# A change to a kernel

A Trainium2 kernel in Tile. Each change is traced through the code before it is run; then its result is given, and at the end why.

## The inputs

From the reference program:

~~~python
D_MODEL = 1024
BATCH = 1
SEQ = 2048
DEPTH = 1
CHUNK = 64
D_SSM = D_MODEL // 2
SSM_GROUP = 16
N_SSM_GROUPS = D_SSM // SSM_GROUP
SSM_STATE = 64
D_RWKV = D_MODEL // 2
RWKV_HEAD = 64
N_RWKV_HEADS = D_RWKV // RWKV_HEAD
DECAY_LORA = 64
AAA_LORA = 64
GATE_LORA = 128
D_RWKV_IN = 3 * D_RWKV + GATE_LORA + DECAY_LORA + AAA_LORA
D_IN = D_SSM + D_RWKV_IN + 2 * D_MODEL
D_FF = 4 * D_MODEL
RMS_EPS = 1e-6
GN_EPS = 64e-5
L2_EPS = 1e-12
MIN_NEG_REAL = -1e-4
kernel_name = "hybrid_s5_rwkv7_gated_block"
_first_inputs = setup_inputs
_narrow_inputs = setup_inputs
~~~

The reference program's inputs, by name, type and shape:

~~~text
x: float32 [1, 2048, 1024]
norm1_g: float32 [1, 1024]
w_in: float32 [1, 1024, 4352]
lam_re: float32 [1, 32, 64]
lam_im: float32 [1, 32, 64]
log_dt: float32 [1, 32]
b_re: float32 [1, 32, 64, 16]
b_im: float32 [1, 32, 64, 16]
c_re: float32 [1, 32, 16, 64]
c_im: float32 [1, 32, 16, 64]
d_skip: float32 [1, 512]
w_glu: float32 [1, 512, 512]
b_glu: float32 [1, 512]
mu_rwkv: float32 [1, 1792]
w0: float32 [1, 512]
w2: float32 [1, 64, 512]
a0: float32 [1, 512]
a2: float32 [1, 64, 512]
g2: float32 [1, 128, 512]
k_k: float32 [1, 512]
k_a: float32 [1, 512]
r_k: float32 [1, 8, 64]
lnx_g: float32 [1, 512]
lnx_b: float32 [1, 512]
w_branch: float32 [1, 1024, 1024]
w_out: float32 [1, 1024, 1024]
norm2_g: float32 [1, 1024]
w_ff1: float32 [1, 1024, 4096]
w_ff2: float32 [1, 4096, 1024]
norm_f_g: float32 [1024]
~~~

## The kernel

This version passes the check below. Parts that the changes do not touch are left out, as marked.

~~~python
import math
from contextlib import ExitStack
import numpy as np
import concourse.bass as bass
import concourse.tile as tile
from concourse import mybir
from concourse._compat import with_exitstack
F32 = mybir.dt.float32
F32R = mybir.dt.float32r
U32 = mybir.dt.uint32
I32 = mybir.dt.int32
ACTF = mybir.ActivationFunctionType
ALU = mybir.AluOpType
PSUM = bass.MemoryType.PSUM
DRAM = bass.MemoryType.DRAM
S = 2048
# ... lines 17 to 21 left out
VEC = ["norm1_g", "mu_rwkv", "norm2_g", "b_glu", "w0", "a0", "k_k", "k_a", "r_k", "lnx_g", "lnx_b"]
# ... lines 23 to 28 left out
NVEC = _o
# ... lines 30 to 59 left out
    for _ in main:
        for _ in range(ratio):
# ... lines 62 to 65 left out
        for _ in g:
            pass
def robin(*gens):
    gens = [g for g in gens if g is not None]
    live = [g for g in gens if not getattr(g, "side", False)]
# ... lines 71 to 76 left out
class Side:
    side = True
# ... lines 79 to 94 left out
def mm3(nc, ps, wh, wl, xh, xl, start, stop):
    nc.tensor.matmul(ps, wh, xl, start=start, stop=False)
    nc.tensor.matmul(ps, wl, xh, start=False, stop=False)
    nc.tensor.matmul(ps, wh, xh, start=False, stop=stop)
class Net:
    pass
# ... lines 101 to 111 left out
def rms_scale(nc, pool, K, xt, name, sq):
    ss = pool.tile([128, 1], F32, tag="ss", name=f"ss{name}", bufs=2)
    nc.scalar.activation(sq, xt, ACTF.Square, accum_out=ss)
    rs = pool.tile([128, 1], F32, tag="rs", name=f"rs{name}", bufs=2)
    nc.gpsimd.tensor_scalar(rs, ss, 1.0 / DM, 1e-6, op0=ALU.mult, op1=ALU.add)
    rq = pool.tile([128, 1], F32, tag="rq", name=f"rq{name}", bufs=2)
    nc.gpsimd.tensor_tensor(rq, rs, K.mhalf, op=ALU.pow)
    return rq
def s5_prep(nc, io, pool, R):
# ... lines 121 to 128 left out
    V = nc.vector
    lr, li = t16("lr"), st[:, 16:32]
    V.tensor_scalar(lr, st[:, 0:16], -1e-4, None, op0=ALU.min)
    dt = t16("dt")
    MAGIC = 12582912.0
    en, er, ep, ex = t16("en"), t16("er"), t16("ep"), t16("ex")
    ei = [pool.tile([128, 16], I32, name=f"ei{i}") for i in range(2)]
    LN2 = split_const(math.log(2.0), 3)
    def exp16(out, x):
        V.tensor_scalar(ex, x, -200.0, 200.0, op0=ALU.max, op1=ALU.min)
        V.tensor_scalar(en, ex, 1.0 / math.log(2.0), None, op0=ALU.mult)
        V.tensor_scalar(en, en, MAGIC, None, op0=ALU.add)
        V.tensor_scalar(en, en, MAGIC, None, op0=ALU.subtract)
        V.scalar_tensor_tensor(er, en, -LN2[0], ex, op0=ALU.mult, op1=ALU.add)
        for part in LN2[1:]:
            V.scalar_tensor_tensor(er, en, -part, er, op0=ALU.mult, op1=ALU.add)
        V.tensor_scalar(ep, er, 1.0 / 40320, None, op0=ALU.mult)
        for k in range(7, 0, -1):
            V.scalar_tensor_tensor(ep, ep, 1.0 / math.factorial(k), er, op0=ALU.add, op1=ALU.mult)
        V.tensor_scalar(ep, ep, 1.0, None, op0=ALU.add)
        V.tensor_scalar(ex, en, -126.0, 127.0, op0=ALU.max, op1=ALU.min)
        V.tensor_tensor(en, en, ex, op=ALU.subtract)
        V.tensor_scalar(en, en, -126.0, 127.0, op0=ALU.max, op1=ALU.min)
        for i, a in enumerate((ex, en)):
            V.tensor_scalar(a, a, 127.0, None, op0=ALU.add)
# ... lines 154 to 158 left out
    V.tensor_tensor(al, lr, dt, op=ALU.mult)
    V.tensor_tensor(th, li, dt, op=ALU.mult)
    exp16(mag, al)
    kq, r0 = t16("kq"), t16("r0")
    V.tensor_scalar(kq, th, 1.0 / (2.0 * math.pi), None, op0=ALU.mult)
    V.tensor_scalar(kq, kq, MAGIC, None, op0=ALU.add)
    V.tensor_scalar(kq, kq, MAGIC, None, op0=ALU.subtract)
    cur = th
    for part in split_const(2.0 * math.pi, 4):
        V.scalar_tensor_tensor(r0, kq, -part, cur, op0=ALU.mult, op1=ALU.add)
        cur = r0
    V.tensor_scalar(r0, r0, math.pi, -math.pi, op0=ALU.min, op1=ALU.max)
    ra, sn, cs = t16("ra"), t16("sn"), t16("cs")
    V.scalar_tensor_tensor(ra, r0, -1.0, r0, op0=ALU.mult, op1=ALU.max)
    V.tensor_scalar(ra, ra, -1.0, math.pi / 2, op0=ALU.mult, op1=ALU.add)
    nc.scalar.activation(sn, r0, ACTF.Sin)
    nc.scalar.activation(cs, ra, ACTF.Sin)
    yield
    PW = pool.tile([128, 2, 9, 16], F32, name="PW")
    PR = pool.tile([128, 2, 9, 16], F32, name="PR")
    A8 = pool.tile([128, 2, 12, 16], F32, name="A8")
    NI = pool.tile([128, 2, 12, 16], F32, name="NI")
    V.tensor_tensor(PW[:, 0, 1, :], mag, cs, op=ALU.mult)
# ... lines 182 to 185 left out
    def cmul(orr, oi, ar, ai, br, bi):
        V.tensor_tensor(c1, ai, bi, op=ALU.mult)
        V.tensor_tensor(c2, ai, br, op=ALU.mult)
        V.tensor_tensor(orr, ar, br, op=ALU.mult)
        V.tensor_tensor(oi, ar, bi, op=ALU.mult)
        V.tensor_tensor(orr, orr, c1, op=ALU.subtract)
        V.tensor_tensor(oi, oi, c2, op=ALU.add)
# ... lines 193 to 195 left out
    for k in range(9):
        nc.gpsimd.tensor_copy(PR[:, :, k, :], PW[:, :, 8 - k, :])
# ... lines 198 to 205 left out
    V.tensor_tensor(den, lr, lr, op=ALU.mult)
    V.tensor_tensor(c1, li, li, op=ALU.mult)
    V.tensor_tensor(den, den, c1, op=ALU.add)
    V.reciprocal(den, den)
    V.tensor_scalar(xm1, PW[:, 0, 1, :], 1.0, None, op0=ALU.subtract)
    V.tensor_tensor(c1, xm1, lr, op=ALU.mult)
    V.tensor_tensor(c2, PW[:, 1, 1, :], li, op=ALU.mult)
    V.tensor_tensor(c1, c1, c2, op=ALU.add)
    V.tensor_tensor(qr, c1, den, op=ALU.mult)
    V.tensor_tensor(c1, PW[:, 1, 1, :], lr, op=ALU.mult)
    V.tensor_tensor(c2, xm1, li, op=ALU.mult)
    V.tensor_tensor(c1, c1, c2, op=ALU.subtract)
    V.tensor_tensor(qi, c1, den, op=ALU.mult)
    R.PW, R.PR, R.A8, R.NI, R.qr, R.qi = PW, PR, A8, NI, qr, qi
def s5_stream(tc, nc, K, io, R, u_d, z_d, pool, ps):
    NP = 2
    V = nc.vector
    def pin(f):
        return lambda *a, **k: tc.keep_in_program_order(f(*a, **k))
    PW, PR, A8, NI, qr, qi = R.PW, R.PR, R.A8, R.NI, R.qr, R.qi
    bc = pool.tile([128, 4, 16, 16], F32, name="bc")
    nc.sync.dma_start(bc, io["bc"])
    bb = pool.tile([128, 2, 16, 16], F32, name="bb")
    t256 = pool.tile([128, 16, 16], F32, tag="tg", name="t256")
    qrb = qr.unsqueeze(2).to_broadcast([128, 16, 16])
    qib = qi.unsqueeze(2).to_broadcast([128, 16, 16])
    V.tensor_tensor(bb[:, 0], bc[:, 0], qrb, op=ALU.mult)
    V.tensor_tensor(t256, bc[:, 1], qib, op=ALU.mult)
    V.tensor_tensor(bb[:, 0], bb[:, 0], t256, op=ALU.subtract)
    V.tensor_tensor(bb[:, 1], bc[:, 1], qrb, op=ALU.mult)
    V.tensor_tensor(t256, bc[:, 0], qib, op=ALU.mult)
# ... lines 237 to 256 stand in the diff
        tg = pool.tile([128, NP, 8, 16], F32, tag="tg", name=f"tg{q}")
        shp = [128, NP, 8, 16]
        def pw(a, i, lo):
# ... lines 260 to 279 stand in the diff
            F0[:, 1].rearrange("p g t m -> p (g t m)"), F0[:, 1].rearrange("p g t m -> p (g t m)"), -1.0,
            tg.rearrange("p g t m -> p (g t m)"), op0=ALU.mult, op1=ALU.subtract)
        yield
        pe = s5ps(f"pE{q}")
        for ri in range(2):
# ... lines 285 to 310 stand in the diff
        m1 = pool.tile([128, 2, NP, 32], F32, tag="m1", name=f"m1{q}")
        m2 = pool.tile([128, 2, NP, 32], F32, tag="m2", name=f"m2{q}")
        def step(dst, src, k, n):
            shp = [128, 2, NP, n]
            d1, d2 = m1[:, :, :, 0:n], m2[:, :, :, 0:n]
            V.tensor_tensor(d1, src, A8[:, 0:1, k, p0:p0 + NP].unsqueeze(3).to_broadcast(shp), op=ALU.mult)
            V.tensor_tensor(d2, src[:, ::-1], NI[:, :, k, p0:p0 + NP].unsqueeze(3).to_broadcast(shp), op=ALU.mult)
            V.tensor_tensor(d1, d1, d2, op=ALU.add)
# ... lines 319 to 330 stand in the diff
            f2 = pool.tile([128, 2, 31, 7], F32, tag="f2", name=f"f2{q}_{g}")
            car = XB[:, :, g, 0:31, 7:8]
# ... lines 333 to 361 stand in the diff
        psm = st.enter_context(tc.tile_pool(name="a_psm", bufs=4, space=PSUM, reuse_waits="tile"))
        pss = st.enter_context(tc.tile_pool(name="a_pss", bufs=4, space=PSUM, reuse_waits="tile"))
        HH, HL = [], []
        def open_half(i):
            for n, H in (("hh", HH), ("hl", HL)):
                hpool = st.enter_context(tc.tile_pool(name=f"a_{n}{i}", bufs=1, reuse_waits="tile"))
                H.append(hpool.tile([128, NK, S // 2], F32R, name=f"{n}{i}"))
        g1 = K.vec("norm1_g")
        rp = st.enter_context(tc.tile_pool(name="a_r", bufs=1, reuse_waits="tile"))
        R = Net()
        open_half(0)
        with ExitStack() as s2:
            xp, np_, up = (s2.enter_context(tc.tile_pool(name=n, bufs=1, side="right", reuse_waits="tile"))
                           for n in ("a_x", "a_n", "a_u"))
            wu = []
            def norm_window(w, xq=None):
# ... lines 378 to 388 left out
                for k in range(NK):
# ... lines 390 to 394 left out
                    nc.scalar.activation(hh, pt, ACTF.Copy, scale=g1[:, k:k + 1])
                    nc.vector.scalar_tensor_tensor(hl, pt, g1[:, k:k + 1], hh, op0=ALU.mult, op1=ALU.subtract)
                    if k % 2:
                        yield
            def u_window(w):
                o = 512 * (w % 2)
                for m in range(4):
                    pu = psm.tile([128, 512], F32, tag="mm", name=f"u{w}_{m}")
                    for k in range(NK):
                        mm3(nc, pu, wu[0][:, m, k], wu[1][:, m, k], HH[w // 2][:, k, o:o + 512],
# ... lines 405 to 408 left out
                    nc.scalar.copy(us.rearrange("p t c -> p c t"), pu.rearrange("p (c t) -> p c t", t=8))
                    nc.scalar.dma_start(u_d[128 * m:128 * m + 128, :, 64 * w:64 * w + 64], us)
                    yield
            def wu_load(xq):
# ... lines 413 to 415 left out
                for m in range(4):
# ... lines 417 to 419 left out
                    for ks in (slice(0, 4), slice(4, 8)):
                        nc.gpsimd.tensor_tensor(wul[:, m, ks], wr[:, ks], wuh[:, m, ks], op=ALU.subtract)
                    yield
            with tc.tile_pool(name="a_x8", bufs=1, reuse_waits="tile") as x8:
# ... lines 424 to 430 left out
        lp = st.enter_context(tc.tile_pool(name="a_l", bufs=1, reuse_waits="tile"))
        wp = st.enter_context(tc.tile_pool(name="a_w", bufs=2, reuse_waits="tile"))
        mu = K.vec("mu_rwkv")
        om = wp.tile([128, 14], F32, name="om", bufs=1)
        nc.vector.tensor_scalar(om, mu, -1.0, 1.0, op0=ALU.mult, op1=ALU.add)
        def load(m):
            wr = wp.tile([128, NK, 128], F32, tag="wr", name=f"wr{m}", bufs=1)
            nc.sync.dma_start(wr, io["win"][m])
            wh = wp.tile([128, NK, 128], F32R, tag="wh", name=f"wh{m}")
            wl = wp.tile([128, NK, 128], F32R, tag="wl", name=f"wl{m}")
            nc.scalar.copy(wh, wr)
            nc.gpsimd.tensor_tensor(wl, wr, wh, op=ALU.subtract)
            return wh, wl
        def dense():
            late = Late()
            nxt = first
            side = []
            for mi, m in enumerate(order):
# ... lines 449 to 451 left out
                last = None
                if m % 3 == 0 and m < 16:
                    w = m // 3 - 2
                    o = 512 * (w % 2)
                    for j, H in enumerate((HH, HL)):
                        tc.keep_in_program_order(
                            nc.sync.dma_start(h_d[j, w], H[w // 2][:, :, o:o + 512].bitcast(F32)))
                i = m - 4
                for w in range(NW):
                    pp = psm.tile([128, 512], F32, tag="mm", name=f"p{m}_{w}")
                    o = 512 * (w % 2)
                    for k in range(NK):
                        mm3(nc, pp, wh[:, k], wl[:, k], HH[w // 2][:, k, o:o + 512], HL[w // 2][:, k, o:o + 512],
# ... lines 465 to 471 stand in the diff
                    nc.vector.scalar_tensor_tensor(sg[:, 1:512], pp[:, 0:511], mu[:, i:i + 1], sg[:, 1:512],
                                                   op0=ALU.mult, op1=ALU.add)
                    if w:
                        nc.vector.scalar_tensor_tensor(sg[:, 0:1], last, mu[:, i:i + 1], sg[:, 0:1],
                                                       op0=ALU.mult, op1=ALU.add)
                    if w < NW - 1:
                        last = wp.tile([128, 1], F32, tag="lc", name=f"lc{m}_{w}")
                        nc.vector.tensor_copy(last, pp[:, 511:512])
                    if m == 17:
                        side.extend(low_rank(w, sg))
                    else:
                        if m == 16:
                            nc.scalar.activation(sg, sg, ACTF.Sigmoid)
                        late.put(lambda i=i, w=w, sg=sg: nc.sync.dma_start(
                            pm_d[128 * i:128 * i + 128, 512 * w:512 * w + 512], sg))
                    yield
            late.flush()
        def low_rank(w, sg):
            xh = lp.tile([128, 512], F32R, tag="xh", name=f"xh{w}")
            xl = lp.tile([128, 512], F32R, tag="xl", name=f"xl{w}")
# ... lines 492 to 507 stand in the diff
        nc.sync.dma_start(lrr, io["lora"])
        lrh = lp.tile([128, 512], F32R, name="lrh")
        lrl = lp.tile([128, 512], F32R, name="lrl")
        nc.scalar.copy(lrh, lrr)
        nc.gpsimd.tensor_tensor(lrl, lrr, lrh, op=ALU.subtract)
        weave(dense(), s5_stream(tc, nc, K, io, R, u_d, z_d, sp, pss), ratio=2)
def phase_b(tc, nc, K, io, pm_d, ob_d, h_d, gt_d, inv_d):
    V, A, P, T = nc.vector, nc.scalar, nc.gpsimd, nc.tensor
    NS = S // 128
    with ExitStack() as st:
        gt = st.enter_context(tc.tile_pool(name="b_t", bufs=1, side="right", reuse_waits="tile"))
        gw = st.enter_context(tc.tile_pool(name="b_w", bufs=1, side="right", reuse_waits="tile"))
        cp = st.enter_context(tc.tile_pool(name="b_c", bufs=1, side="right", reuse_waits="tile"))
        ep = st.enter_context(tc.tile_pool(name="b_e", bufs=1, reuse_waits="tile"))
        xp = st.enter_context(tc.tile_pool(name="b_x", bufs=3, reuse_waits="tile"))
        ip = st.enter_context(tc.tile_pool(name="b_i", bufs=1, reuse_waits="tile"))
        psd = st.enter_context(tc.tile_pool(name="b_pd", bufs=2, space=PSUM, reuse_waits="tile"))
        psg = st.enter_context(tc.tile_pool(name="b_pg", bufs=2, space=PSUM, reuse_waits="tile"))
        psi = st.enter_context(tc.tile_pool(name="b_pi", bufs=2, space=PSUM, reuse_waits="tile"))
# ... lines 527 to 535 left out
        A.copy(bor, bo)
# ... lines 537 to 542 left out
        k_k, k_a, r_k = (K.vec(n) for n in ("k_k", "k_a", "r_k"))
        lg, lb = K.vec("lnx_g"), K.vec("lnx_b")
        ika = cp.tile([128, 4], F32, name="ika")
        V.tensor_scalar(ika, k_a, -1.0, 1.0, op0=ALU.mult, op1=ALU.add)
# ... lines 547 to 552 left out
        SB = [cp.tile([128, 4, 128], F32, name=f"SB{i}") for i in range(2)]
        for t in SB:
            P.memset(t, 0.0)
        def gps(n):
            return psg.tile([128, 512], F32, tag="g", name=n)
        D = [dict() for _ in range(NS)]
        def load(s):
            d = D[s]
            for i, n in enumerate(("rm", "km", "vm")):
                d[n] = xp.tile([128, 4, 128], F32, tag=n, name=f"{n}{s}", bufs=3 if n == "vm" else 2)
                nc.sync.dma_start(d[n], pm_d[512 * i:512 * i + 512, 128 * s:128 * s + 128].rearrange(
                    "(h p) t -> p h t", p=128))
            d["sgx"] = xp.tile([128, 128], F32, tag="sgx", name=f"sgx{s}", bufs=4)
            nc.sync.dma_start(d["sgx"], pm_d[1536:1664, 128 * s:128 * s + 128])
            for i, n in enumerate(("sig", "aa")):
                d[n] = xp.tile([128, 4, 128], F32, tag=n, name=f"{n}{s}", bufs=2)
                nc.sync.dma_start(d[n], pm_d[1664 + 512 * i:2176 + 512 * i, 128 * s:128 * s + 128].rearrange(
# ... lines 570 to 575 stand in the diff
                load(0)
            if s + 1 < NS:
                load(s + 1)
            rm, km, vm, sig, aa = (d[n] for n in ("rm", "km", "vm", "sig", "aa"))
            def tmp(n):
                return ep.tile([128, 4, 128], F32, tag=n, name=f"{n}{s}")
            kr = tmp("kr")
            V.tensor_tensor(kr, km, k_k.unsqueeze(2).to_broadcast([128, 4, 128]), op=ALU.mult)
            yield
            BK = xp.tile([128, 4, 4, 64], F32, tag="BK", name=f"BK{s}", bufs=2)
            d["BK"] = BK
            kt, bt = BK[:, :, 0::3, :], BK[:, :, 1:3, :]
            sq = tmp("sq")
            A.activation(fl(sq), fl(kr), ACTF.Square)
# ... lines 590 to 592 left out
            V.tensor_tensor_scan(fl(e1), rst, fl(sig), 0.0, op0=ALU.mult, op1=ALU.add)
# ... lines 594 to 597 left out
            for c in range(2):
                V.tensor_tensor(ev[:, :, c, :], ev[:, :, c, :],
                                cmid[:, :, 2 * s + c:2 * s + c + 1].to_broadcast([128, 4, 64]), op=ALU.subtract)
            P.tensor_copy(eend[:, :, 2 * s + 1:2 * s + 3], ev[:, :, :, 63])
            P.tensor_tensor(sig, e1, sig, op=ALU.subtract)
            ga = gam[:, :, 2 * s:2 * s + 2]
            P.tensor_tensor(ga, eend[:, :, 2 * s:2 * s + 2], cm, op=ALU.add)
            yield
            e3 = tmp("e3")
            A.activation(fl(e3), fl(e1), ACTF.Exp, scale=KAPPA)
            A.activation(fl(e1), fl(e1), ACTF.Exp, scale=-KAPPA)
            for h in range(4):
                kf = ep.tile([128, 128], F32, tag=f"kf{h}", name=f"kf{s}_{h}")
                P.tensor_scalar(kf, aa[:, h], k_a[:, h:h + 1], ika[:, h:h + 1], op0=ALU.mult, op1=ALU.add)
# ... lines 612 to 614 left out
            A.activation(fl(sig), fl(sig), ACTF.Exp, scale=-KAPPA)
            A.activation(ga, ga, ACTF.Exp, scale=-KAPPA)
            AR = xp.tile([128, 4, 2, 128], F32, tag="AR", name=f"AR{s}", bufs=2)
            d["AR"] = AR
            V.tensor_tensor(AR[:, :, 1, :], rm, e1, op=ALU.mult)
            np_ = gps(f"n{s}")
            xh = ep.tile([128, 512], F32R, tag="xh", name=f"xh{s}")
            xl = ep.tile([128, 512], F32R, tag="xl", name=f"xl{s}")
            A.copy(xh, fl(sq))
            P.tensor_tensor(xl, fl(sq), xh, op=ALU.subtract)
            yield
            T.matmul(np_, bor, xl, start=True, stop=False)
            T.matmul(np_, bor, xh, start=False, stop=True)
# ... lines 628 to 633 left out
            V.scalar_tensor_tensor(AR[:, :, 0, :], sq, 1e24, sig, op0=ALU.min, op1=ALU.mult)
            AG = xp.tile([128, 2, 4, 2, 64], F32, tag="AG", name=f"AG{s}", bufs=2)
            d["AG"] = AG
            for c in range(2):
                P.tensor_tensor(AG[:, c], AR[:, :, :, 64 * c:64 * c + 64],
# ... lines 639 to 645 left out
            bp = gps(f"bo{s}")
            T.matmul(bp, bo, fl(rm), start=True, stop=True)
            P.tensor_tensor(kt, km.rearrange("p h (c t) -> p h c t", c=2), e3.rearrange("p h (c t) -> p h c t", c=2),
                            op=ALU.mult)
            bv = xp.tile([128, 4, 128], F32, tag="bv", name=f"bv{s}", bufs=3)
            V.tensor_tensor(fl(bv), bp, fl(vm), op=ALU.mult)
            d["bv"] = bv
            yield
        def halves(c):
            return slice(64 * c, 64 * c + 64), slice(64 - 64 * c, 128 - 64 * c)
        def quarters(c):
            return slice(64 - 64 * c, 96 - 64 * c), slice(96 - 64 * c, 128 - 64 * c)
        def inv(s):
            d = D[s]
            AR, BK, vm = d["AR"], d["BK"], d["vm"]
            VU = ip.tile([128, 2, 512], F32, tag="VU", name=f"VU{s}", bufs=2)
            KB = ip.tile([128, 2, 512], F32, tag="KB", name=f"KB{s}", bufs=2)
            TM = [ip.tile([128, 4, 2, 2, 64], F32, tag=f"TM{c}", name=f"TM{c}_{s}", bufs=2) for c in range(2)]
# ... lines 664 to 676 stand in the diff
                for b in range(4):
                    rr = slice(64 - 64 * c + 16 * b, 80 - 64 * c + 16 * b)
                    nc.sync.dma_start(
                        inv_d[s, 0].rearrange("(h q) (i t) -> q i h t", q=8, i=16)[4 * c + b],
                        TM[c][rr, :, :, 0, 16 * b:16 * b + 16].rearrange("p h e t -> p (h e) t"))
            NC = ip.tile([64, 16, 16], F32, tag="NC", name=f"NC{s}", bufs=2)
            nc.sync.dma_start(NC.rearrange("p i t -> p (i t)"), inv_d[s, 0])
            Y = ip.tile([128, 8, 64], F32, tag="Y", name=f"Y{s}", bufs=2)
            X = ip.tile([128, 8, 64], F32, tag="X", name=f"X{s}", bufs=1)
            d.update(Y=Y, X=X)
            P.memset(Y, 0.0)
            YC = ip.tile([64, 16, 16], F32, tag="YC", name=f"YC{s}", bufs=2)
            P.tensor_copy(YC, i16[0:64])
            vp = gps(f"vt{s}")
            for h in range(4):
                T.matmul(vp[:, 128 * h:128 * h + 128], vm[:, h], cent, start=True, stop=True)
            for c in range(2):
                vc = slice(64 * c, 64 * c + 64)
                A.copy(VU[vc, c, :], vp[vc, :])
            yield
            yt = ip.tile([64, 64], F32, tag="yt", name=f"yt{s}")
            for k in range(15, 0, -1):
# ... lines 699 to 702 left out
                V.tensor_tensor(YC[:, 0:k, k:16], YC[:, 0:k, k:16], tv, op=ALU.add)
                if k % 5 == 0:
                    yield
            nc.sync.dma_start(inv_d[s, 1], YC.rearrange("p i t -> p (i t)"))
            for c in range(2):
                for b in range(4):
                    rr = slice(64 - 64 * c + 16 * b, 80 - 64 * c + 16 * b)
                    nc.sync.dma_start(
                        Y[rr, :, 16 * b:16 * b + 16],
                        inv_d[s, 1].rearrange("(h q) (i t) -> q i h t", q=8, i=16)[4 * c + b])
            V.transpose(X.rearrange("p h t -> p (h t)"), Y.rearrange("p h t -> p (h t)"))
            for _ in range(2):
                yield
            for c in range(2):
                kp = gps(f"kb{s}_{c}")
                for h in range(4):
                    T.transpose(kp[:, 128 * h:128 * h + 128], BK[:, h, 2 * c:2 * c + 2, :].rearrange("p a t -> p (a t)"),
# ... lines 720 to 730 stand in the diff
            for _ in levels(s):
                for _ in range(3):
                    yield
        def levels(s):
# ... lines 735 to 753 stand in the diff
            Ps = ip.tile([128, 8, 32], F32, tag="Pt", name=f"Ps{s}_32", bufs=2)
            for h in range(8):
                for c in range(2):
                    lo, hi = quarters(c)
                    T.matmul(pp[hi, 32 * h:32 * h + 32], TM[c][lo, h // 2, h % 2, 0, 32:64], X[lo, h, 0:32],
                             start=True, stop=True)
            for c in range(2):
                hi = quarters(c)[1]
                A.copy(Ps[hi].rearrange("p h t -> p (h t)"), pp[hi, 0:256])
            yield
            dp = psi.tile([128, 512], F32, tag="i", name=f"D{s}_32")
            for h in range(8):
                for c in range(2):
                    lo, hi = quarters(c)
                    T.matmul(dp[lo, 32 * h:32 * h + 32], Ps[hi, h, :], Y[hi, h, 32:64], start=True, stop=True)
            for c in range(2):
                lo = quarters(c)[0]
                A.copy(Y[lo, :, 32:64], dp[lo, 0:256].rearrange("p (h t) -> p h t", h=8))
        def chain(s):
            d = D[s]
            AG, VU, KB, TM, Y, MV = d["AG"], d["VU"], d["KB"], d["TM"], d["Y"], d["MV"]
            yp = psy.tile([128, 512], F32, tag="y", name=f"y{s}")
            for c in range(2):
                n = 2 * s + c
                tc_, uc = halves(c)
                S0, S1 = SB[n % 2], SB[(n + 1) % 2]
                if n < 2 * NS - 1:
                    SG = ip.tile([128, 4, 64], F32, tag="SG", name=f"SG{n}", bufs=1)
                    for e in range(2):
                        er = slice(64 * e, 64 * e + 64)
                        P.tensor_tensor(SG[er], S0[er, :, er], gam[er, :, n:n + 1].to_broadcast([64, 4, 64]), op=ALU.mult)
                rp = psc.tile([128, 512], F32, tag="c", name=f"R{n}")
                for h in range(4):
                    T.matmul(rp[uc, 128 * h:128 * h + 128], AG[:, c, h, 0], S0[:, h, :], start=True, stop=True)
                R = ip.tile([128, 512], F32, tag="R", name=f"Rs{n}", bufs=2)
                V.tensor_tensor(R[uc, :], rp[uc, :], MV[uc, :], op=ALU.add)
                yield
                up = psc.tile([128, 512], F32, tag="c", name=f"U{n}")
                for h in range(8):
                    T.matmul(up[uc, 64 * h:64 * h + 64], Y[uc, h, :], R[uc, 64 * h:64 * h + 64],
                             start=True, stop=True)
                A.copy(VU[uc, c, :], up[uc, :])
                yield
                if n < 2 * NS - 1:
                    sp = psc.tile([128, 512], F32, tag="c", name=f"S{n}")
                    for h in range(4):
                        for e in range(2):
                            o = 128 * h + 64 * e
                            T.matmul(sp[64 * e:64 * e + 64, 64 * h:64 * h + 64], KB[:, c, o:o + 64],
                                     VU[:, c, o:o + 64], start=True, stop=True)
                for h in range(4):
                    for e in range(2):
                        er = slice(64 * e, 64 * e + 64)
                        o = 128 * h + 64 * e
                        yo = yp[er, 128 * h + 64 * c:128 * h + 64 * c + 64]
                        T.matmul(yo, S0[:, h, er], AG[:, c, h, 1], start=True, stop=False)
                        T.matmul(yo, VU[:, c, o:o + 64], TM[c][:, h, e, 1, :], start=False, stop=True)
                if n < 2 * NS - 1:
                    for e in range(2):
                        er = slice(64 * e, 64 * e + 64)
                        V.tensor_tensor(S1[er, :, er], SG[er], sp[er, 0:256].rearrange("p (h t) -> p h t", h=4),
                                        op=ALU.add)
                yield
            ys = ip.tile([128, 512], F32, tag="ys", name=f"ys{s}", bufs=2)
            A.copy(ys, yp)
            y2 = ip.tile([128, 512], F32, tag="y2", name=f"y2{s}")
            A.activation(y2, yp, ACTF.Square)
            yield
            vp = gps(f"var{s}")
            T.matmul(vp, bo64, y2, start=True, stop=True)
            A.activation(y2, vp, ACTF.Sqrt, bias=geps)
# ... lines 825 to 829 left out
            gp = gps(f"gt{s}")
            for h in range(4):
                T.matmul(gp[:, 128 * h:128 * h + 128], g2[:, 128 * h:128 * h + 128], d["sgx"], start=True, stop=True)
            bv = d["bv"]
            for h in range(4):
                hs = slice(128 * h, 128 * h + 128)
                V.tensor_scalar(ys[:, hs], ys[:, hs], lg[:, h:h + 1], lb[:, h:h + 1], op0=ALU.mult, op1=ALU.add)
            P.tensor_tensor(ys, ys, fl(bv), op=ALU.add)
# ... lines 838 to 841 left out
        def gates():
            late = Late()
            def loadw(m):
# ... lines 845 to 849 left out
                A.copy(wh, wr)
                P.tensor_tensor(wl, wr, wh, op=ALU.subtract)
                return wh, wl
            nxt = loadw(0)
            for w in range(NW):
                hs = []
                for k in range(NK):
# ... lines 857 to 861 left out
                    hs.append(r)
                for _ in range(5):
                    yield
                for m in range(16):
# ... lines 866 to 869 left out
                    pp = psd.tile([128, 512], F32, tag="d", name=f"gp{j}")
                    for k in range(NK):
                        mm3(nc, pp, wh[:, k], wl[:, k], hs[k][0], hs[k][1], k == 0, k == NK - 1)
                        if k % 2 and k < NK - 1:
                            yield
                    sg = gt.tile([128, 512], F32, tag="sg", name=f"gs{j}", bufs=2)
                    A.copy(sg, pp)
                    late.put(lambda m=m, w=w, sg=sg: nc.sync.dma_start(
                        gt_d[128 * m:128 * m + 128, 512 * w:512 * w + 512], sg))
# ... lines 879 to 885 left out
        for _ in gg:
            pass
def phase_c(tc, nc, K, io, z_d, oa_d, ob_d, gt_d, x1_d):
    V, A, P, T = nc.vector, nc.scalar, nc.gpsimd, nc.tensor
    with ExitStack() as st:
        psm = [st.enter_context(tc.tile_pool(name=f"c_m{i}", bufs=4, space=PSUM, reuse_waits="tile")) for i in range(2)]
        turn = [0]
        wp = st.enter_context(tc.tile_pool(name="c_w", bufs=1, reuse_waits="tile"))
        wbh = wp.tile([128, 8, NK, 128], F32R, name="wbh")
        wbl = wp.tile([128, 8, NK, 128], F32R, name="wbl")
        def bank(n, i=None):
# ... lines 897 to 899 left out
            return psm[i].tile([128, 512], F32, tag="m", name=n)
        def load_wbr():
            for f in range(8):
                wr = wp.tile([128, NK, 128], F32, tag="wr", name=f"wbr{f}", bufs=2)
                nc.sync.dma_start(wr, io["wbr"][f])
                A.copy(wbh[:, f], wr)
                P.tensor_tensor(wbl[:, f], wr, wbh[:, f], op=ALU.subtract)
                yield
        op = st.enter_context(tc.tile_pool(name="c_o", bufs=1, side="right", reuse_waits="tile"))
        def loado(w):
            r = []
            ts = slice(512 * w, 512 * w + 512)
            for i, src in enumerate((oa_d, ob_d)):
# ... lines 913 to 916 left out
        def splito(w, r):
# ... lines 918 to 920 left out
            for k in range(8):
                A.copy(oh[:, k], r[k // 4][:, k % 4])
                V.tensor_tensor(ol[:, k], r[k // 4][:, k % 4], oh[:, k], op=ALU.subtract)
                yield
        cur = []
        with ExitStack() as s2:
            gp = s2.enter_context(tc.tile_pool(name="c_g", bufs=2, reuse_waits="tile"))
            gq = s2.enter_context(tc.tile_pool(name="c_q", bufs=1, reuse_waits="tile"))
            wgh = gq.tile([128, 4, 512], F32R, name="wgh")
            wgl = gq.tile([128, 4, 512], F32R, name="wgl")
            bg = K.vec("b_glu")
            def loadz(w):
                zt = gp.tile([128, 4, 8, 64], F32, tag="zt", name=f"zt{w}", bufs=3)
                for k in range(4):
                    nc.sync.dma_start(zt[:, k], z_d[128 * k:128 * k + 128, :, 64 * w:64 * w + 64])
                return zt.rearrange("p k t c -> p k (t c)")
            def tr(w, zs):
                zh = gp.tile([128, 4, 512], F32R, tag="zh", name=f"zh{w}")
                zl = gp.tile([128, 4, 512], F32R, tag="zl", name=f"zl{w}")
                for k in range(4):
                    A.copy(zh[:, k], zs[:, k])
                    V.tensor_tensor(zl[:, k], zs[:, k], zh[:, k], op=ALU.subtract)
                return zs, zh, zl
            late = Late()
            def glu():
                zs = loadz(0)
                wr = [wp.tile([128, NK, 128], F32, tag="wr", name=f"wgr{k}", bufs=2) for k in range(2)]
# ... lines 948 to 952 left out
                for k in range(4):
                    A.copy(wgh[:, k], wr[k // 2][:, k % 2])
                    V.tensor_tensor(wgl[:, k], wr[k // 2][:, k % 2], wgh[:, k], op=ALU.subtract)
                yield
                for w in range(NW):
                    z32, zh, zl = zc
                    for m in range(4):
                        pp = bank(f"g{w}_{m}")
                        for k in range(4):
                            ws = slice(128 * m, 128 * m + 128)
                            mm3(nc, pp, wgh[:, k, ws], wgl[:, k, ws], zh[:, k], zl[:, k], k == 0, k == 3)
                        sg = gq.tile([128, 512], F32, tag="sg", name=f"sg{w}_{m}", bufs=3)
                        A.activation(sg, pp, ACTF.Sigmoid, bias=bg[:, m:m + 1])
                        so = gq.tile([128, 512], F32, tag="so", name=f"so{w}_{m}", bufs=3)
                        V.tensor_tensor(so.rearrange("p (c t) -> p t c", t=8), sg.rearrange("p (t c) -> p t c", t=8),
                                        z32[:, m].rearrange("p (t c) -> p t c", t=8), op=ALU.mult)
                        late.put(lambda w=w, m=m, so=so: nc.sync.dma_start(
                            oa_d[128 * m:128 * m + 128, 512 * w:512 * w + 512], so))
# ... lines 971 to 982 left out
        xp = st.enter_context(tc.tile_pool(name="c_x", bufs=2, reuse_waits="tile"))
        def loadg(f, w):
            ts = slice(512 * w, 512 * w + 512)
# ... lines 986 to 1001 left out
        for w in range(NW):
# ... lines 1003 to 1008 left out
            for f in range(8):
# ... lines 1010 to 1012 left out
                for i in range(2):
                    pp = bank(f"b{w}_{f}_{i}")
# ... lines 1015 to 1059 left out
def phase_d(tc, nc, K, io, x1_d, out):
    V, A, P, T = nc.vector, nc.scalar, nc.gpsimd, nc.tensor
    HS = S // 2
# ... lines 1063 to 1065 left out
    with ExitStack() as st:
        ps2 = st.enter_context(tc.tile_pool(name="d_2", bufs=4, space=PSUM, reuse_waits="tile"))
        ps1 = st.enter_context(tc.tile_pool(name="d_1", bufs=4, space=PSUM, reuse_waits="tile"))
# ... lines 1069 to 1071 left out
        wp = st.enter_context(tc.tile_pool(name="d_w", bufs=2, reuse_waits="tile"))
        xp = st.enter_context(tc.tile_pool(name="d_x", bufs=2, reuse_waits="tile"))
# ... lines 1074 to 1092 left out
        def norm(half, hh, hl):
            for wi in range(2):
# ... lines 1095 to 1098 left out
                for i in range(4):
                    t = 4 * wi + i
                    r0 = half * HS + 128 * t
# ... lines 1102 to 1124 left out
        def half_block(half, hh, hl, nrm, tail):
# ... lines 1126 to 1132 left out
            def ff1(m, wi, w1, md):
                wh, wl = w1
                pp = ps1.tile([128, 512], F32, tag="1", name=f"f{half}_{m}_{wi}")
# ... lines 1136 to 1143 left out
            def fin(t):
# ... lines 1145 to 1151 left out
                r0 = half * HS + 128 * t
                late.put(lambda r0=r0, a=acc[t]: nc.sync.dma_start(out[r0:r0 + 128, :], a))
            def ff2(mids, ws2, last):
                for t in range(NT):
                    tsl = slice(128 * t, 128 * t + 128)
                    for n in range(2):
                        ns = slice(512 * n, 512 * n + 512)
                        pp = ps2.tile([128, 512], F32, tag="2", name=f"s{half}_{t}_{n}")
# ... lines 1160 to 1170 left out
            for b in range(NF // FB):
                ms = [b * FB + j for j in range(FB)]
                mids = [mid(m) for m in ms]
                if b == 0:
# ... lines 1175 to 1188 left out
                    for t in range(NT):
                        acc.append(hp.tile([128, DM], F32, tag=f"acc{t}", name=f"acc{half}_{t}"))
                        r0 = half * HS + 128 * t
# ... lines 1192 to 1214 left out
        hs = [([], []), ([], [])]
        n0 = norm(0, *hs[0])
        n1 = norm(1, *hs[1])
        for _ in range(7):
# ... lines 1219 to 1222 left out
def setup(tc, nc, st, io):
    K = Net()
    cp = st.enter_context(tc.tile_pool(name="glob", bufs=1))
    ca = cp.tile([128, NCST_A], F32, name="csta")
    nc.sync.dma_start(ca, io["cst"][:, 0:NCST_A])
    vec = cp.tile([128, NVEC], F32, name="vec")
    nc.sync.dma_start(vec, io["vec"])
    K.ident = ca[:, 0:128]
    K.r7 = ca[:, 128:144]
    K.mhalf = cp.tile([128, 1], F32, name="mhalf")
    nc.gpsimd.memset(K.mhalf, -0.5)
    K.ss = cp.tile([128, 2, 16], F32, name="ss1")
    K.rq = cp.tile([128, 16], F32, name="rq1")
    K.vec = lambda n: vec[:, VOFF[n]:VOFF[n] + VEC_N.get(n, 4)]
# ... lines 1237 to 1264 left out
def tile_hybrid_block(ctx: ExitStack, tc: tile.TileContext, io: dict, out: bass.AP):
    nc = tc.nc
    dp = ctx.enter_context(tc.tile_pool(name="dram", bufs=1, space=DRAM))
    u_d = dp.tile([512, 8, S // 8], F32, name="u_d")
    pm_d = dp.tile([2688, S], F32, name="pm_d")
# ... lines 1270 to 1277 left out
        K = setup(tc, nc, ctx, io)
# ... lines 1279 to 1297 left out
~~~

## The check

Each version is built for the chip and then run in the instruction-level simulator with its race detector on. The run must end, and the outputs must be finite and agree with the reference within bounds. A version can fail by a data race, a semaphore race, a deadlock, NaN or inf, wrong values, a read of memory that it has not written, or a refusal by the build. The simulator fills memory that was never written with NaN and refuses most reads of bytes that still belong to an earlier tile. Tile gives a tile its slot at its first write; tiles of one tag take their slots in the order in which the code first writes them, while other ready work may be reordered; a deadlock over slots is found when the kernel is built.

## Change 1, to the kernel above

~~~diff
--- before.py
+++ after.py
@@ -237,20 +237,23 @@
     V.tensor_tensor(bb[:, 1], bb[:, 1], t256, op=ALU.add)
     CB = pool.tile([128, 2, NP, 2, 16], F32, name="CB")
     X = pool.tile([128, 2, NP, 257], F32, name="X")
-    TZ = pool.tile([128, 2 * NP, 8, 16], F32, name="TZ")
+    TZs = [pool.tile([128, 2 * NP, 8, 16], F32, name=f"TZ{i}") for i in range(2)]
     nc.gpsimd.memset(CB, 0.0)
     nc.gpsimd.memset(X, 0.0)
-    nc.gpsimd.memset(TZ, 0.0)
+    for t in TZs:
+        nc.gpsimd.memset(t, 0.0)
     yield
     def s5ps(n):
         return ps.tile([128, 512], F32, tag="s5", name=n)
-    for q in range(16 // NP):
-        p0 = q * NP
-        f0 = q * 32 * NP
-        fw = 32 * NP
-        uT = pool.tile([128, 2 * NP, 256], F32, tag="uT", name=f"uT{q}", bufs=2)
+    NQ = 16 // NP
+    fw = 32 * NP
+    Q = [Net() for _ in range(NQ)]
+    def prep(q):
+        p0, f0 = q * NP, q * fw
+        r = Q[q]
+        r.uT = pool.tile([128, 2 * NP, 256], F32, tag="uT", name=f"uT{q}", bufs=2)
         for t in range(8):
-            nc.sync.dma_start(uT[16 * t:16 * t + 16], u_d[f0:f0 + fw, t, :].rearrange("(g m) c -> m g c", m=16))
+            nc.sync.dma_start(r.uT[16 * t:16 * t + 16], u_d[f0:f0 + fw, t, :].rearrange("(g m) c -> m g c", m=16))
         dsk = pool.tile([128, fw], F32, tag="dsk", name=f"dsk{q}", bufs=2)
         nc.sync.dma_start(dsk, io["dsk"][:, f0:f0 + fw].partition_broadcast(128))
         G = pool.tile([128, 2, NP, 8, 16], F32, tag="G", name=f"G{q}")
@@ -260,20 +263,21 @@
             return a[:, i, lo:lo + 8, p0:p0 + NP].rearrange("p t g -> p g t").unsqueeze(3).to_broadcast(shp)
         def mb(a, i):
             return a[:, i, p0:p0 + NP, :].unsqueeze(2).to_broadcast(shp)
-        V.tensor_tensor(G[:, 0], pw(PR, 0, 1), mb(bb, 0), op=ALU.mult)
-        V.tensor_tensor(tg, pw(PR, 1, 1), mb(bb, 1), op=ALU.mult)
-        V.tensor_tensor(G[:, 0], G[:, 0], tg, op=ALU.subtract)
-        V.tensor_tensor(G[:, 1], pw(PR, 0, 1), mb(bb, 1), op=ALU.mult)
-        V.tensor_tensor(tg, pw(PR, 1, 1), mb(bb, 0), op=ALU.mult)
-        V.tensor_tensor(G[:, 1], G[:, 1], tg, op=ALU.add)
+        for i in range(2):
+            V.tensor_tensor(G[:, i], pw(PR, 0, 1), mb(bb, i), op=ALU.mult)
+            V.tensor_tensor(tg, pw(PR, 1, 1), mb(bb, 1 - i), op=ALU.mult)
+            V.tensor_tensor(G[:, i], G[:, i], tg, op=ALU.add if i else ALU.subtract)
+            yield
         for e in range(2):
             rr = slice(64 * e, 64 * e + 64)
             nc.gpsimd.tensor_copy(CB[rr, 0, :, e, :], bc[rr, 2, p0:p0 + NP, :])
             nc.gpsimd.tensor_scalar(CB[rr, 1, :, e, :], bc[rr, 3, p0:p0 + NP, :], -1.0, None, op0=ALU.mult)
-        F0 = pool.tile([128, 2, NP, 8, 16], F32, tag="F0", name=f"F0{q}")
+        F0 = pool.tile([128, 2, NP, 8, 16], F32, tag="F0", name=f"F0{q}", bufs=2)
+        r.F0 = F0
         V.tensor_tensor(F0[:, 0], pw(PW, 0, 1), mb(bc, 2), op=ALU.mult)
         V.tensor_tensor(tg, pw(PW, 1, 1), mb(bc, 3), op=ALU.mult)
         V.tensor_tensor(F0[:, 0], F0[:, 0], tg, op=ALU.subtract)
+        yield
         V.tensor_tensor(F0[:, 1], pw(PW, 1, 1), mb(bc, 2), op=ALU.mult)
         V.tensor_tensor(tg, pw(PW, 0, 1), mb(bc, 3), op=ALU.mult)
         V.scalar_tensor_tensor(
@@ -285,26 +289,32 @@
             for g in range(NP):
                 o = (ri * NP + g) * 128
                 pin(nc.tensor.transpose)(pe[:, o:o + 128], G[:, ri, g].rearrange("p t m -> p (t m)"), K.ident)
-        E = pool.tile([128, 2, NP, 128], F32, tag="E", name=f"E{q}")
-        nc.scalar.copy(E.rearrange("p r g e -> p (r g e)"), pe[:, 0:2 * NP * 128])
+        r.E = pool.tile([128, 2, NP, 128], F32, tag="E", name=f"E{q}")
+        nc.scalar.copy(r.E.rearrange("p r g e -> p (r g e)"), pe[:, 0:2 * NP * 128])
         pk = s5ps(f"pK{q}")
         for g in range(NP):
             for ri in range(2):
                 pin(nc.tensor.matmul)(pk[:, g * 32:g * 32 + 32], G[:, ri, g].rearrange("p t m -> p (t m)"),
                                  CB[:, ri, g].rearrange("p e m -> p (e m)"), start=(ri == 0), stop=(ri == 1))
+        yield
         KK = pool.tile([128, 2 * NP, 16], F32, tag="KK", name=f"KK{q}")
         V.tensor_tensor(KK, K.r7.unsqueeze(1).to_broadcast([128, 2 * NP, 16]),
                         dsk.rearrange("p (g m) -> p g m", m=16), op=ALU.mult)
         V.tensor_tensor(KK.rearrange("p g m -> p (g m)"), KK.rearrange("p g m -> p (g m)"), pk[:, 0:fw], op=ALU.add)
+        r.TZ = TZs[q % 2]
         for t in range(8):
-            nc.sync.dma_start(TZ[0:16 * (t + 1), :, t, :], KK[16 * (7 - t):128, :, :])
+            nc.sync.dma_start(r.TZ[0:16 * (t + 1), :, t, :], KK[16 * (7 - t):128, :, :])
         yield
+    yield from prep(0)
+    for q in range(NQ):
+        p0, f0 = q * NP, q * fw
+        r = Q[q]
         for g in range(NP):
             px = s5ps(f"px{q}_{g}")
             for ri in range(2):
                 for e in range(2):
                     pin(nc.tensor.matmul)(px[64 * e:64 * e + 64, ri * 256:ri * 256 + 256],
-                                     E[:, ri, g, 64 * e:64 * e + 64], uT[:, 2 * g + e, :], start=True, stop=True)
+                                     r.E[:, ri, g, 64 * e:64 * e + 64], r.uT[:, 2 * g + e, :], start=True, stop=True)
             nc.scalar.copy(X[:, :, g, 1:257], px.rearrange("p (r c) -> p r c", r=2))
         yield
         XB = X[:, :, :, 1:257].rearrange("p r g (b i) -> p r g b i", i=8)
@@ -319,12 +329,11 @@
             V.tensor_tensor(dst, dst, d1, op=ALU.add)
         for i in range(1, 8):
             step(XB[:, :, :, :, i], XB[:, :, :, :, i - 1], 0, 32)
-            if i % 3 == 0:
-                yield
+            yield
         for j in range(5):
             n = 32 - (1 << j)
             step(XB[:, :, :, 32 - n:32, 7], XB[:, :, :, 0:n, 7], 7 + j, n)
-        yield
+            yield
         for g in range(NP):
             shp = [128, 2, 31, 7]
             f1 = pool.tile([128, 2, 31, 7], F32, tag="f1", name=f"f1{q}_{g}")
@@ -333,29 +342,30 @@
             V.tensor_tensor(f1, A8[:, 0:1, 0:7, p0 + g].unsqueeze(2).to_broadcast(shp), car.to_broadcast(shp), op=ALU.mult)
             V.tensor_tensor(f2, NI[:, :, 0:7, p0 + g].unsqueeze(2).to_broadcast(shp), car[:, ::-1].to_broadcast(shp),
                             op=ALU.mult)
+            yield
             V.tensor_tensor(f1, f1, f2, op=ALU.add)
             dst = XB[:, :, g, 1:32, 0:7]
             V.tensor_tensor(dst, dst, f1, op=ALU.add)
             yield
-        for _ in range(12):
-            yield
-        zt = pool.tile([128, NP, 2, 256], F32, tag="zt", name=f"zt{q}")
+        if q + 1 < NQ:
+            yield from prep(q + 1)
         py = [s5ps(f"py{q}_{e}") for e in range(2)]
         for g in range(NP):
             cs = slice(256 * g, 256 * g + 256)
             for ri in range(2):
                 for e in range(2):
                     rr = slice(64 * e, 64 * e + 64)
-                    pin(nc.tensor.matmul)(py[e][:, cs], F0[rr, ri, g].rearrange("p t m -> p (t m)"),
+                    pin(nc.tensor.matmul)(py[e][:, cs], r.F0[rr, ri, g].rearrange("p t m -> p (t m)"),
                                           X[rr, ri, g, 0:256], start=(ri == 0), stop=False)
             for e in range(2):
-                pin(nc.tensor.matmul)(py[e][:, cs], TZ[:, 2 * g + e].rearrange("p t m -> p (t m)"), uT[:, 2 * g + e, :], start=False, stop=True)
+                pin(nc.tensor.matmul)(py[e][:, cs], r.TZ[:, 2 * g + e].rearrange("p t m -> p (t m)"),
+                                      r.uT[:, 2 * g + e, :], start=False, stop=True)
             yield
         for e in range(2):
-            nc.scalar.activation(zt[:, :, e, :], py[e].rearrange("p (g c) -> p g c", g=NP), ACTF.Gelu_apprx_tanh)
+            nc.scalar.activation(r.uT.rearrange("p (g e) c -> p g e c", e=2)[:, :, e, :], py[e].rearrange("p (g c) -> p g c", g=NP), ACTF.Gelu_apprx_tanh)
         for t in range(8):
             nc.sync.dma_start(z_d[f0:f0 + fw, t, :].rearrange("(g m) c -> m g c", m=16),
-                              zt[16 * t:16 * t + 16].rearrange("p g e c -> p (g e) c"))
+                              r.uT[16 * t:16 * t + 16])
         yield
 def phase_a(tc, nc, K, io, u_d, pm_d, h_d, z_d):
     with ExitStack() as st:
@@ -465,7 +475,7 @@
                             k == 0, k == NK - 1)
                         if k == 3:
                             yield
-                        if side and k in (0, 2, 4, 6):
+                        if side and k in (2, 6):
                             side.pop(0)()
                     sg = wp.tile([128, 512], F32, tag="sg", name=f"sg{m}_{w}", bufs=3)
                     nc.scalar.activation(sg, pp, ACTF.Copy, scale=om[:, i:i + 1])
@@ -492,16 +502,19 @@
             nc.scalar.activation(sg[0:64], sg[0:64], ACTF.Tanh)
             nc.scalar.copy(xh, sg)
             nc.vector.tensor_tensor(xl, sg, xh, op=ALU.subtract)
-            def go(e, h):
-                er = slice(64 * e, 64 * e + 64)
+            def go(h):
                 hs = slice(128 * h, 128 * h + 128)
-                pp = psm.tile([128, 512], F32, tag="mm", name=f"lr{w}_{e}{h}")
-                mm3(nc, pp, lrh[er, hs], lrl[er, hs], xh[er], xl[er], True, True)
-                so = wp.tile([128, 512], F32, tag="sg", name=f"lo{w}_{e}{h}", bufs=3)
-                nc.scalar.activation(so, pp, ACTF.Sigmoid, bias=K.vec(("w0", "a0")[e])[:, h:h + 1])
-                r0 = 1664 + 512 * e + 128 * h
-                nc.sync.dma_start(pm_d[r0:r0 + 128, 512 * w:512 * w + 512], so)
-            return [lambda e=e, h=h: go(e, h) for e in range(2) for h in range(4)]
+                pp = [psm.tile([128, 512], F32, tag="mm", name=f"lr{w}_{e}{h}") for e in range(2)]
+                for j, (a, b) in enumerate(((lrh, xl), (lrl, xh), (lrh, xh))):
+                    for e in range(2):
+                        er = slice(64 * e, 64 * e + 64)
+                        tc.keep_in_program_order(nc.tensor.matmul(pp[e], a[er, hs], b[er], start=(j == 0), stop=(j == 2)))
+                for e in range(2):
+                    so = wp.tile([128, 512], F32, tag="sg", name=f"lo{w}_{e}{h}", bufs=3)
+                    nc.scalar.activation(so, pp[e], ACTF.Sigmoid, bias=K.vec(("w0", "a0")[e])[:, h:h + 1])
+                    r0 = 1664 + 512 * e + 128 * h
+                    nc.sync.dma_start(pm_d[r0:r0 + 128, 512 * w:512 * w + 512], so)
+            return [lambda h=h: go(h) for h in range(4)]
         order = [17, 16] + list(range(4, 16))
         first = load(order[0])
         lrr = wp.tile([128, 512], F32, tag="sg", name="lrr", bufs=3)
@@ -570,6 +583,8 @@
                     "(h p) t -> p h t", p=128))
         def fl(a):
             return a.rearrange("p h t -> p (h t)")
+        def pin(f):
+            return lambda *a, **k: tc.keep_in_program_order(f(*a, **k))
         def elem(s):
             d = D[s]
             if s == 0:
@@ -664,13 +679,15 @@
             d.update(VU=VU, KB=KB, TM=TM)
             for c in range(2):
                 tc_ = slice(64 * c, 64 * c + 64)
+                mps = [gps(f"m{s}_{c}{e}") for e in range(2)]
+                for h in range(4):
+                    for e in range(2):
+                        er = slice(64 * e, 64 * e + 64)
+                        o = 128 * h
+                        pin(T.matmul)(mps[e][:, o:o + 128], BK[er, h, 2 * c:2 * c + 2, :], AR[er, h, :, tc_],
+                                      start=True, stop=True)
                 for e in range(2):
-                    er = slice(64 * e, 64 * e + 64)
-                    mp = gps(f"m{s}_{c}{e}")
-                    for h in range(4):
-                        o = 128 * h
-                        T.matmul(mp[:, o:o + 128], BK[er, h, 2 * c:2 * c + 2, :], AR[er, h, :, tc_], start=True, stop=True)
-                    V.tensor_tensor(TM[c][:, :, e], mp.rearrange("p (h m t) -> p h m t", h=4, m=2),
+                    V.tensor_tensor(TM[c][:, :, e], mps[e].rearrange("p (h m t) -> p h m t", h=4, m=2),
                                     msi.unsqueeze(1).to_broadcast([128, 4, 2, 64]), op=ALU.mult)
                 yield
             for c in range(2):
@@ -720,11 +737,11 @@
                                 K.ident)
                 A.copy(KB[:, c, :], kp)
             mv = gps(f"mv{s}")
-            for c in range(2):
-                vc, uc = halves(c)
-                for h in range(8):
-                    T.matmul(mv[uc, 64 * h:64 * h + 64], TM[c][vc, h // 2, h % 2, 0, :], VU[vc, c, 64 * h:64 * h + 64],
-                             start=True, stop=True)
+            for h in range(8):
+                for c in range(2):
+                    vc, uc = halves(c)
+                    pin(T.matmul)(mv[uc, 64 * h:64 * h + 64], TM[c][vc, h // 2, h % 2, 0, :],
+                                  VU[vc, c, 64 * h:64 * h + 64], start=True, stop=True)
             MV = ip.tile([128, 512], F32, tag="MV", name=f"MV{s}", bufs=2)
             A.copy(MV, mv)
             d["MV"] = MV
@@ -735,19 +752,19 @@
             d = D[s]
             TM, X, Y = d["TM"], d["X"], d["Y"]
             pp = psi.tile([128, 512], F32, tag="i", name=f"P{s}_16")
-            for c in range(2):
-                uc = halves(c)[1]
-                for h in range(8):
-                    T.matmul(pp[uc, 64 * h:64 * h + 64], TM[c][uc, h // 2, h % 2, 0, :], X[uc, h, :],
-                             start=True, stop=True)
+            for h in range(8):
+                for c in range(2):
+                    uc = halves(c)[1]
+                    pin(T.matmul)(pp[uc, 64 * h:64 * h + 64], TM[c][uc, h // 2, h % 2, 0, :], X[uc, h, :],
+                                  start=True, stop=True)
             Ps = ip.tile([128, 8, 64], F32, tag="Ps", name=f"Ps{s}_16", bufs=2)
             A.copy(Ps.rearrange("p h t -> p (h t)"), pp)
             yield
             dp = psi.tile([128, 512], F32, tag="i", name=f"D{s}_16")
-            for c in range(2):
-                uc = halves(c)[1]
-                for h in range(8):
-                    T.matmul(dp[uc, 64 * h:64 * h + 64], Ps[uc, h, :], Y[uc, h, :], start=True, stop=True)
+            for h in range(8):
+                for c in range(2):
+                    uc = halves(c)[1]
+                    pin(T.matmul)(dp[uc, 64 * h:64 * h + 64], Ps[uc, h, :], Y[uc, h, :], start=True, stop=True)
             V.copy_predicated(Y, lvl.unsqueeze(1).to_broadcast([128, 8, 64]), dp.rearrange("p (h t) -> p h t", h=8))
             V.transpose(X.rearrange("p h t -> p (h t)"), Y.rearrange("p h t -> p (h t)"))
             pp = psi.tile([128, 512], F32, tag="i", name=f"P{s}_32")
~~~

### Trace

1. The diff by hunk.
   - s5 setup: `TZ` becomes two tiles `TZs`, both memset. `NQ`, `fw`, `Q` and the generator `prep(q)` appear; `uT` is now `r.uT`.
   - prep body: the `G` operations become a loop over `i`, `F0` gets `bufs=2`, and yields are added.
   - prep tail: `r.E`, `pk`, `KK`, `r.TZ = TZs[q % 2]`, then `yield from prep(0)` and the main loop.
   - Recurrence: yields only. `prep(q + 1)` replaces 12 idle yields before `py`.
   - Output: `zt` goes; the Gelu writes into `r.uT`, and the `z_d` stores read it.
   - dense and low_rank: pops at k in (2, 6); `go(h)` does both halves e with two `mm` banks and pinned matmuls.
   - phase_b: a `pin` helper; `m{s}_c{e}` takes two `g` banks at once; `mv`, `P16` and `D16` are issued h-outer, c-inner, pinned.

2. Names. `prep` has its own `p0`, `f0`, `r`, `shp` and `tg`, so `pw` and `mb` use the prep's q even when it runs inside iteration q-1. The main loop sets `p0, f0` and `r = Q[q]` itself, and `step` reads that `p0`. Every later read of the old `uT`, `E`, `F0` and `TZ` is now through `r`. `r.TZ` is set in `prep` before any `py` of that q. Closed.

3. G arithmetic. i=0: PR0·bb0 - PR1·bb1. i=1: PR0·bb1 + PR1·bb0. These are the old six lines in the same order.

4. Does prep(q+1) overwrite anything that q still needs?
   - First trip: prep(0), px(0), the recurrence, prep(1), py(0).
   - `uT`, bufs=2: uT0 and uT1 both live. uT2 is loaded in iteration 1, after the `z_d` stores of q=0 were written in the code, so it waits for them through the slot.
   - `F0`, bufs=2: F0 of 0 is read by py(0), and F0 of 1 has the other slot.
   - `TZs`: TZs[0] for 0, TZs[1] for 1; prep(2) writes TZs[0] after py(0), a tracked write-after-read.
   - `E` is last read by px(q), traced before prep(q+1) writes the next.
   - `CB`, `G`, `KK`, `tg` and `dsk` are read only inside prep, and the DMAs that read KK are traced before the next KK.
   - `X` is not touched by prep, and px(q+1) comes after py(q).
   - Middle trip q=3: prep(4) uses TZs[0], which py(2) finished with. Last trip q=7: `q + 1 < NQ` is 8 < 8, so no prep runs.

5. Is any byte of the second TZ unwritten? DMA t writes partitions 0 to 16(t+1)-1 of column block t; the rest must be zero. Both tiles are memset, and every q writes the same region, so the zeros survive reuse. Closed.

6. Gelu into uT. The view `"p (g e) c -> p g e c"` is [128, 2, 2, 256]; at e it is [128, 2, 256], matching `py[e]` as (g=2, c=256). The last matmuls reading uT, `r.TZ[...]` with `r.uT[:, 2 * g + e, :]`, precede the Gelu in the code, and both px and py matmuls are tracked accessors. The store source `r.uT[16t:16t+16]` is [16, 4, 256]; the destination `(g m) c -> m g c` over 64 rows is [16, 4, 256]. Same layout as `zt`. The output is fp32 in SBUF, legal for ScalarE.

7. Space in that pool, per partition. TZ adds 4·8·16·4 = 2048 bytes. F0's second slot adds 2·2·8·16·4 = 2048, and zt removed gives back 2·2·256·4 = 4096 if the pool's default is one buffer; the line that opens `sp` is left out. With one buffer growth is zero; with more, zt gave back more.

8. PSUM tag `s5`, 4 banks. The first-write order is pe0, pk0, px, px, pe1, pk1, py, py, and so on. pk is evacuated after a yield, but nothing else takes `s5` meanwhile. At py, px0 and px1 were evacuated and pe1 and pk1 have evacuations traced earlier. Pinned matmuls traced one right after another keep the code order on TensorE, and each matmul's inputs are produced by earlier code. In each py bank, group g=0 gets its stop before g=1's `first_mm`, so the bits cleared belong to a finished group.

9. low_rank. The triples (lrh,xl), (lrl,xh), (lrh,xh) with start at j=0 and stop at j=2 equal `mm3`. Row tiles 0-63 and 64-127 alternate, but each e has its own `mm` bank, which satisfies the Trainium skill's PSUM page: two row tiles may not write one bank × quadrant together. The biases, `r0` and the set of (e,h) are covered by 4 calls, formerly 8.

10. Can the pairing stall `mm` or `sg`? In one window pp takes a bank at k=0, a pair comes at k=2 and another at k=6: five first writes on four banks. The second pair waits for the first pair's Sigmoids, which need only `sg` slots. The `sg` order is unchanged in count: four `lo` tiles per window, each with its store traced before the next is allocated. Four pops of one became two pops of two, so `late` sees the same sequence.

11. The `xh` backlog. Each m=17 window adds 4 calls and later windows pop 2, just as 8 against 4 before.
   - The write of xh1 is traced while the w=0 calls h=2,3 are still to come, and it must wait for them.
   - Those calls are traced in window 2, and their pinned matmuls stand before every w=1 matmul. So xh1 waits on earlier pinned work, and w=1 waits on xh1: no cycle.
   - At window (16,0), sg17_2 and sg17_3 can both be held awaiting xh. One `sg` slot remains, enough for `lo` to pass one at a time; w1 h3 then frees xh1, and sg17_2 follows.
   - 16 calls are drained by the 56 windows at two each.

12. phase_b `mps` with two `g` banks and psg bufs=2. mps[0] and mps[1] fill both, then the V operations release both before c=1. Earlier `g` tiles (np, bo, var, gt, vt, kb, mv) have evacuations on ACT or V that do not need the mps. Row tiles e=0 and e=1 write separate banks.

13. `mv`, `P16`, `D16`: now two row tiles alternate within one bank. Is this a collision? For mv, c=0 reads rows 0-63 and writes partitions 64-127; c=1 reads rows 64-127 and writes 0-63. The Trainium skill's PSUM page measured different quadrants of one bank as clean for pairs of different engines, and reports the TensorE row-tile error for one bank × quadrant. It also quotes a stricter vendor rule, that different row tiles may not use the same bank at once. The unchanged 32-level code alternates c inside h likewise, with row tiles `lo` and outputs `pp[hi]` in one bank, and runs cleanly under this check. Each matmul is start and stop on its own, and `first_mm` clears only the quadrants written, so the halves do not disturb each other.

14. Pin order in phase_b. Within each s the pins are m, mv, P16, D16 in dependency order. Across s, X and Ps reuse waits on matmuls traced earlier. `T.matmul` through `keep_in_program_order` is the form phase A uses. No cycle shows.

15. Weighing. The riskiest new accesses are the in-place Gelu on `r.uT`, closed by the tracked order after the py matmuls and by bufs=2, and the alternating row tiles in `mv`, closed by disjoint quadrants. Residual doubt lies with the left-out `Late` and `weave` lines. The forecast is a pass.

Verdict before the run: it passes the check (chance of passing: 84 in 100).

### Result

The version passed the check. It also gave the right result on a Trainium2 chip.

## Why change 1 passed

A near version was refused by the build:

~~~text
ValueError: Not enough space for pool "a_w" with 26.125 kb per partition, max_allocated=0 in MemoryType.SB. There was 21.28125 kb per partition left
  Pool allocated at kernel.py:443
  line 1313, in kernel: tile_hybrid_block(tc, io, out)
~~~

From that version to this one:

~~~diff
--- before.py
+++ after.py
@@ -290,5 +290,5 @@
                 o = (ri * NP + g) * 128
                 pin(nc.tensor.transpose)(pe[:, o:o + 128], G[:, ri, g].rearrange("p t m -> p (t m)"), K.ident)
-        r.E = pool.tile([128, 2, NP, 128], F32, tag="E", name=f"E{q}", bufs=2)
+        r.E = pool.tile([128, 2, NP, 128], F32, tag="E", name=f"E{q}")
         nc.scalar.copy(r.E.rearrange("p r g e -> p (r g e)"), pe[:, 0:2 * NP * 128])
         pk = s5ps(f"pK{q}")
@@ -350,5 +350,4 @@
         if q + 1 < NQ:
             yield from prep(q + 1)
-        zt = pool.tile([128, NP, 2, 256], F32, tag="zt", name=f"zt{q}")
         py = [s5ps(f"py{q}_{e}") for e in range(2)]
         for g in range(NP):
@@ -364,8 +363,8 @@
             yield
         for e in range(2):
-            nc.scalar.activation(zt[:, :, e, :], py[e].rearrange("p (g c) -> p g c", g=NP), ACTF.Gelu_apprx_tanh)
+            nc.scalar.activation(r.uT.rearrange("p (g e) c -> p g e c", e=2)[:, :, e, :], py[e].rearrange("p (g c) -> p g c", g=NP), ACTF.Gelu_apprx_tanh)
         for t in range(8):
             nc.sync.dma_start(z_d[f0:f0 + fw, t, :].rearrange("(g m) c -> m g c", m=16),
-                              zt[16 * t:16 * t + 16].rearrange("p g e c -> p (g e) c"))
+                              r.uT[16 * t:16 * t + 16])
         yield
 def phase_a(tc, nc, K, io, u_d, pm_d, h_d, z_d):
~~~

The place most easily broken is SBUF space. The near version's message says pool `a_w` needed 26.125 kb per partition with 21.28125 kb left, 4.84375 kb short. That version had `E` at `bufs=2` and a separate `zt`.

One `E` slot is 2·2·128·4 = 2048 bytes; one `zt` is 2·2·256·4 = 4096 bytes. With one buffer as that pool's default (its opening line is left out), the two edits free 6 KiB, so likely 27.28125 kb were left and 1.15625 kb to spare. Dropping the second `E` slot alone would leave 23.28125 kb, dropping `zt` alone 25.28125 kb: both too little (not run).

Against the previous kernel, `TZs` adds 2048 bytes and `F0` with `bufs=2` adds 2048, while the lost `zt` returns 4096: no growth.

The line that pays is the Gelu into `r.uT.rearrange("p (g e) c -> p g e c", e=2)[:, :, e, :]`. It is safe because the last reads of `r.uT`, the `r.TZ` matmuls into `py[e]`, come earlier in the code, and `uT` has `bufs=2` for the next prep's load. A single `E` suffices because px(q) is traced before prep(q+1) writes it. The deciding rule, that a pool must fit in what is left, comes from the message.

The trace in hindsight. The forecast was right. Step 7 decided it: its 2048 + 2048 - 4096 = 0 is the true account. It did not form the total, so it did not see that the margin is likely near 1 kb, and it rested on the left-out line that opens `sp`. Step 6 closed the in-place Gelu that pays for the space, and step 4 the single `E`.



The result settles for this kernel the open doubts about the backlog in steps 10 and 11 and, by its chip run, the alternating row tiles of step 13. Step 15's doubt about the left-out `Late` and `weave` lines did not bite.

To carry over. When a software-pipelining change doubles tiles in an SBUF pool, add the bytes of each new slot against each removed tile, and check that a tile reused as an output has had its last read earlier in the code.
